# A change to a kernel

A Trainium2 kernel in raw Bass. Each change is traced through the code before it is run; then its result is given, and at the end why.

## The inputs

From the reference program:

~~~python
D_MODEL = 1024
BATCH = 1
SEQ = 256
DEPTH = 2
N_A_LAYERS = DEPTH // 2
N_B_LAYERS = DEPTH - N_A_LAYERS
RET_HEADS = 4
RET_QK_DIM = D_MODEL // RET_HEADS
RET_V_DIM = 2 * RET_QK_DIM
RET_CHUNK = 128
RET_ROT_BASE = 10000.0
ATT_HEADS = 8
ATT_HEAD_DIM = D_MODEL // ATT_HEADS
ROPE_DIM = ATT_HEAD_DIM // 4
ROPE_THETA = 500000.0
MOBA_BLOCK = 256
MOBA_TOPK = 3
MOBA_Q_CHUNK = 32
N_GROUPS = 4
EXPERTS_PER_GROUP = 4
D_EXPERT = D_MODEL // 2
EXPERT_TOPK = 2
NORM_EPS = 1e-6
DEPTH_2 = 4
N_MIXERS = 3
MEM_LEN = 256
EPS = 1e-6
DA_HEADS = 8
DA_QK_DIM = 64
DA_V_DIM = 2 * DA_QK_DIM
Q_BLOCK = 128
REL_BUCKETS = 32
REL_MAX_DIST = 128
HG_EXPAND = 128
HG_HEADS = D_MODEL // HG_EXPAND
HG_V_DIM = D_MODEL // HG_HEADS
HG_CHUNK = 64
SG_CHUNK = 128
SG_GROUPS = 8
SG_WIDTH = D_MODEL
SG_GROUP_DIM = SG_WIDTH // SG_GROUPS
CA_HEADS = 4
CA_HEAD_DIM = D_MODEL // CA_HEADS
D_FF = int(math.ceil(8 * D_MODEL / 3 / 256)) * 256
N_A = (DEPTH_2 + 2) // 3
N_B = (DEPTH_2 + 1) // 3
def setup_inputs(seed=0):
    out = dict(first_inputs(seed))
    for name, value in second_inputs(seed + 1).items():
        if name != "x":
            out[name + "_2"] = value
    return out
def setup_inputs(seed=0):
    import zlib
    import numpy as np
    out = dict(_drawn_inputs(seed))
    spreads = {}
    factors = {'attn_norm': 3.715,
     'router_expert_b': 7.304,
     'norm_cross_2': 8.0,
     'norm_mem_2': 8.0,
     'norm_final_2': 2.796,
     'da_lk1_2': 3.289,
     'da_lk2_2': 5.79,
     'da_subln_2': 3.051,
     'hg_lower_bounds_2': 4.706,
     'hg_onorm_2': 5.927,
     'sg_vnorm_2': 8.0}
    for name, (base, spread) in spreads.items():
        noise = np.random.default_rng([zlib.crc32(name.encode()), seed]).standard_normal(out[name].shape)
        drawn = base * np.exp(spread * noise) if base else spread * noise
        out[name] = __import__('jax').numpy.asarray(drawn.astype(out[name].dtype))
    for name, factor in factors.items():
        out[name] = (out[name] * factor).astype(out[name].dtype)
    return out
~~~

## The kernel

This version passes the check below. Parts that the changes do not touch are left out, as marked.

~~~python
from contextlib import ExitStack
import math
import concourse.bass as bass
import numpy as np
from concourse import mybir
F32 = mybir.dt.float32
F32R = mybir.dt.float32r
U32 = mybir.dt.uint32
ALU = mybir.AluOpType
ACT = mybir.ActivationFunctionType
AX = mybir.AxisListType
P = 128
S = 256
# ... lines 14 to 26 left out
MOE_UNITS = GROUPS * EXPERTS * D_EXPERT // FU
# ... lines 28 to 48 left out
def v_pieces(s):
    first, each = {"cross": (4, (4, 4, 4, 0)), "diff": (4, (2, 2, 2, 2, 2, 2, 0, 0)),
# ... lines 51 to 58 left out
    def __init__(self, kind, count, chunk=0, src="h", blocks=0, width=0, col=0, halves=1, units=0, moe=None,
                 last=False, func="", fused=False, hook=False, early=False, n_heads=0, comps=1, chunks=1, dv=0, causal=False, scale=1.0, which="", layer=0,
                 by_half=False):
        self.kind = kind
        self.wide, self.out, self.down, self.turn, self.norm, self.h, self.soft, self.heads, self.mixed = (
            count[k] for k in COUNTED)
        self.chunk, self.src, self.blocks, self.width, self.col = chunk, src, blocks, width, col
        self.halves, self.units, self.moe, self.last = halves, units, moe, last
# ... lines 67 to 70 left out
def plan():
    c = dict.fromkeys(COUNTED, 0)
    stages = []
    def add(kind, turns="", what=(), **counted):
# ... lines 75 to 80 left out
    def prenorm(src="h"):
        fused = src == "h" and stages[-1].kind in ("setup", "residual", "gated") and stages[-1].moe is None
        add("prenorm", what=dict(src=src, fused=fused), norm=1)
    def turn(src, mode, chunk=0, hook=False, scale=1.0, by_half=False):
        early = stages[-1].kind == "prenorm" and stages[-1].fused or stages[-1].kind == "linear" and src == "norm"
        add("turn", mode, dict(src=src, chunk=chunk, hook=hook, early=early, scale=scale, by_half=by_half))
    def linear(blocks, width, col=0, chunk=0, func=""):
# ... lines 88 to 90 left out
    def gated(units, moe, last=False):
# ... lines 92 to 104 left out
    linear(2, 6144, col=6 * WIDE)
    turn("k rotated", "p", chunk=KC)
    linear(4, 6144, col=8 * WIDE, func="silu")
# ... lines 108 to 115 left out
    linear(2, 3072, col=1024)
    turn("norm", "s", chunk=KC, hook=True)
    add("rope", what=dict(col=1024), mixed=1)
    linear(2, 3072, chunk=KC)
    turn("k roped", "p", chunk=KC)
    add("rope", what=dict(col=0), mixed=1)
    linear(1, 3072, col=2048)
# ... lines 123 to 129 left out
    for layer in range(4):
        prenorm()
        turn("norm", "s", hook=True)
        if layer % 3 == 0:
# ... lines 134 to 138 left out
            else:
                linear(4, 3072)
# ... lines 141 to 143 left out
        elif layer == 1:
            linear(2, 4096, func="silu")
            linear(2, 4096, col=1024, func="sigmoid")
            add("gates", mixed=1)
            linear(1, 4096, col=2048)
            turn("q", "p")
            linear(1, 4096, col=2560)
            turn("gates", "p", chunk=KC)
            linear(2, 4096, col=3072, func="silu")
            add("hgrn", mixed=2)
            turn("y", "s", hook=True)
        else:
            linear(2, 2048, col=1024, func="gelu")
            add("values")
            linear(2, 2048, func="gelu")
# ... lines 159 to 162 left out
        linear(2, 3072, col=1024, chunk=KC)
        turn("norm", "s", hook=True)
        linear(2, 3072)
# ... lines 166 to 171 left out
        gated(FFN_UNITS, None, last=layer == 3)
# ... lines 173 to 175 left out
PLAN, TOTAL = plan()
# ... lines 177 to 185 left out
def issued(at, v):
    return sum(at(w) is not None for w in range(v))
def moe_of(s):
    m = PLAN[PLAN.index(s) + 3]
    return m.moe if m.kind == "gated" else None
def moes_ahead(n):
    return sum(p.kind == "gated" and p.moe is not None and p.wide <= n for p in PLAN)
def after(s):
    return PLAN[PLAN.index(s) + 1]
def lam_init(layer):
    return 0.8 - 0.6 * math.exp(-0.3 * 3 * layer)
def build(nc, dram, out):
    ctx = ExitStack()
    with ctx:
# ... lines 200 to 220 left out
        ident = sb("ident", P)
# ... lines 222 to 234 left out
        bank = [ctx.enter_context(nc.psum_tensor(f"bank{b}", [P, 512], F32)) for b in range(8)]
# ... lines 236 to 249 left out
        def by_chunk(b):
            return b[:, :].rearrange("p (k m) -> p k m", k=4)
# ... lines 252 to 270 left out
        def gathered_bank(e, b):
            return by_chunk(bank[2 + b]) if e < 2 else bank[2 + b][:, :]
# ... lines 273 to 296 left out
        def columns(s, i):
            return slice(s.col, s.col + WIDE) if s.blocks == 1 else bass.ds(s.col + i * WIDE, WIDE)
# ... lines 299 to 302 left out
        used_w, used_d = sem("used_w"), sem("used_d")
        rows0_done = sem("rows0_done")
        taken = [sem("taken0"), sem("taken1")]
# ... lines 306 to 341 left out
        class Way:
            def __init__(self, n):
# ... lines 344 to 350 left out
                self.silu, self.gated, self.turned, self.kept = (
# ... lines 352 to 355 left out
        def down0(s):
            return sum(p.kind == "gated" and p.moe is None for p in PLAN[:PLAN.index(s)]) + 1
        block = ctx.enter_context(nc.Block())
        @block.sync
        def _(sp):
            def load_wide(n, first=False, moes=0, behind=None):
                for p in range(WP):
                    if not first:
                        sp.wait_ge(split_lw, 4 * (n - 1) + p + 1)
                    if behind is not None:
                        sp.wait_ge(used_mw[1], WP * (STEPS * behind + STEPS - 2) + p + 1)
                    src = dram["wide"][bass.ds(n + MOE_UNITS * moes, 1), p, :, :].rearrange("a p n -> p (a n)")
                    sp.dma_start(stage_w[:, p * PIECE:(p + 1) * PIECE], src).then_inc(landed_w[p], 16)
            def load_down(n, first=False):
                for p in range(DP):
# ... lines 371 to 374 left out
                    src = dram["down"][bass.ds(n + 2 * MOE_UNITS, 1), p, :, :].rearrange("a p n -> p (a n)")
                    sp.dma_start(stage_d[:, p * PIECE:(p + 1) * PIECE], src).then_inc(landed_d[p], 16)
            for t in range(T):
                sp.dma_start(hv[:, t, :], dram["x"][t * P:(t + 1) * P, :]).then_inc(x_in[t], 16)
                if t == 0:
                    sp.dma_start(gain[:, :], dram["gains"][0:1, :].broadcast_to([P, D])).then_inc(gain0_in, 16)
                    sp.dma_start(ident[:, :], dram["ident"]).then_inc(ident_in, 16)
# ... lines 382 to 410 left out
            for s in PLAN:
                if s.kind == "residual" and moe_of(s) is not None:
                    m = PLAN[PLAN.index(s) + 3]
                    blocks = 2 * s.halves
                    for i in range(1, blocks):
                        load_wide(s.wide + i, moes=m.moe)
                        if i == s.halves:
                            sp.wait_ge(turned, 4 * PLAN[PLAN.index(s) + 2].turn)
                            load_pair_wide(m, 0, range(1))
                            load_pair_down(m, 0, range(1))
                elif s.kind in ("linear", "residual", "attention"):
                    blocks = 2 * s.halves if s.kind == "residual" else s.blocks
                    moes = moes_ahead(s.wide)
                    if blocks == 1:
                        load_wide(s.wide + 1, moes=moes)
                    else:
                        with sp.Fori(1, blocks + 1) as i:
                            load_wide(s.wide + i, moes=moes)
                elif s.kind == "gated" and s.moe is not None:
# ... lines 430 to 438 left out
                elif s.kind == "gated":
# ... lines 440 to 448 left out
        def _(pool):
# ... lines 450 to 454 left out
            def root(at, n):
                roots[0] += 1
                pool.wait_ge(mean_ready, roots[0])
                nc.gpsimd.tensor_tensor(stat[:, at:at + n], stat[:, at:at + n],
                                        minus_half[:, :].broadcast_to([P, n]), ALU.pow).then_inc(rooted, 1)
            def load_gain(n):
                pool.wait_ge(normed, 2 * n)
                pool.dma_start(gain[:, :], dram["gains"][n:n + 1, :].broadcast_to([P, D])).then_inc(gain_in, 16)
            def setup():
                link(nc.gpsimd.memset(minus_half[:, :], -0.5))
            def load_retention():
                pool.wait_ge(x_in[1], 16)
                pool.wait_ge(landed_w[WP - 1], 16)
                pool.dma_start(qk[:, 0:512], dram["lambdas"].broadcast_to([P, 512])).then_inc(lam_in, 16)
                pool.dma_start(table[:, :], dram["ret_table"]).then_inc(table_in, 16)
            def after_retention(s):
                pool.wait_ge(table_free, 1)
                pool.wait_ge(turned, 4 * (s.turn + 2))
                for dst, src in ((table[:, 0:ONE0 + 1], dram["small_table"]),
                                 (table[:, 1024:1408], dram["head_gains"].broadcast_to([P, 3 * P])),
                                 (proj[:, CUM0:MASK0 + HG_LEVELS * P], dram["hg_consts"]),
                                 (stat[:, 128:168], dram["router_bias"].broadcast_to([P, 2 * ROUTER]))):
                    pool.dma_start(dst, src).then_inc(late_in, 16)
            def skew_bias():
# ... lines 479 to 481 left out
                rows = bias_dram.rearrange("(h a j) -> h a j", h=8, a=1).broadcast_to([8, P, 384])
# ... lines 483 to 488 left out
            for s in PLAN:
                if s.kind in ("prenorm", "between", "finish"):
# ... lines 491 to 497 left out
                elif s.kind == "hgrn":
# ... lines 499 to 504 left out
                elif s.kind == "turn" and s.src == "q rotated":
# ... lines 506 to 511 left out
                elif s.kind in ("prenorm", "between") and s.norm >= 1:
                    load_gain(s.norm + 1)
                if s.kind == "between":
                    pool.dma_start(tv, dram["mem"].rearrange("(t p) d -> p t d", p=P)).then_inc(mem_in, 16)
                    pool.dma_start(stat[:, 128:160], dram["lower_bounds"]).then_inc(lb_in, 16)
                if s.kind == "linear" and s.width == 2048 and s.col:
                    pool.dma_start(proj[:, 4096:5120], dram["sg_w"]).then_inc(sg_w_in, 16)
                    pool.dma_start(proj[:, 5120:6144], dram["sg_gain"].broadcast_to([P, D])).then_inc(sg_w_in, 16)
                    pool.dma_start(stat[:, 128:136], dram["sg_bias"]).then_inc(sg_w_in, 16)
        @block.scalar
        def _(act):
# ... lines 523 to 549 left out
            def square(s, t):
                mem = s.src == "mem"
# ... lines 552 to 559 left out
            def linear(s):
                out_v = pv(s.width)
                func = {"": ACT.Copy, "silu": ACT.Silu, "sigmoid": ACT.Sigmoid, "gelu": ACT.Gelu}[s.func]
                def one(i):
                    act.wait_ge(rows0_done, s.wide + i + 1)
                    act.activation(out_v[:, 0, columns(s, i)], bank[4][:, :], func).then_inc(taken[0], 1)
                    for p in range(WP - 1):
                        if isinstance(i, int) and i == s.blocks - 1 and p == WP - 2:
                            keep_early(s)
                        high_wide(s.wide + 1 + i, p)
                    if s.func:
                        act.wait_ge(used_w, WP * (s.wide + i + 1))
                        act.activation(out_v[:, 1, columns(s, i)], bank[5][:, :], func).then_inc(taken[1], 1)
                    high_wide(s.wide + 1 + i, WP - 1)
                peeled = s.blocks - after(s).early
# ... lines 575 to 579 left out
                if after(s).early:
                    one(peeled)
            def high_router(s):
                m = PLAN[PLAN.index(s) + 3]
                if m.kind == "gated" and m.moe is not None:
# ... lines 585 to 587 left out
            def residual(s):
                nxt = after(s)
# ... lines 590 to 595 left out
                if moe_of(s) is None:
# ... lines 597 to 599 left out
                if after(nxt).early:
                    square(nxt, 1)
                if moe_of(s) is None:
                    high_wide(s.wide + n, WP - 1)
                if not after(nxt).early:
                    square(nxt, 1)
            def keep_early(s):
                if after(s).early:
                    keep_split(after(s).turn, after(s).chunk, range(2))
# ... lines 609 to 611 left out
            def sparse(s):
# ... lines 613 to 642 left out
                def silu(v):
                    for i in range(2):
                        act.wait_ge(used_mw[i], WP * (steps + v + 1))
                    if v:
                        act.wait_ge(way.gated, v)
# ... lines 648 to 658 left out
                for v in range(STEPS):
# ... lines 660 to 664 left out
                    if gather_at(v) is not None:
                        keep_gathered(gather_at(v))
                    if turn_at(v) is not None:
# ... lines 668 to 689 left out
            def gated(s):
# ... lines 691 to 720 left out
                if s.moe is None and after(s).kind == "prenorm":
                    square(after(s), 0)
                    keep_early(after(s))
                    square(after(s), 1)
# ... lines 725 to 735 left out
            def attention(s):
# ... lines 737 to 752 left out
                def keep_probs(j):
# ... lines 754 to 757 left out
                    src = bank[j % 2]
                    if s.causal:
                        act.activation(proj[:, slot:slot + S], src[:, 0:S], ACT.Copy)
                        ins = act.activation(proj[:, slot + 384:slot + 512], src[:, 384:512], ACT.Copy)
                    else:
                        ins = act.activation(proj[:, slot:slot + 512], src[:, :], ACT.Copy)
                    ins.then_inc(probs_kept, 1)
                def after_pieces(pieces):
                    for b, t, p in map(v_piece_of, pieces):
                        if t:
                            high_wide(s.wide + b + 1, p)
                        elif p == WP - 1:
                            act.wait_ge(rows0_done, s.wide + b + 1)
                            act.activation(pv(s.width)[:, 0, s.col + b * WIDE:s.col + (b + 1) * WIDE], bank[6][:, :],
                                           ACT.Copy).then_inc(taken[0], 1)
# ... lines 773 to 777 left out
                first, each = v_pieces(s)
                after_pieces(range(first))
                H = s.n_heads
                for j in range(H):
# ... lines 782 to 787 left out
                    after_pieces(each[j])
# ... lines 789 to 792 left out
                keep_half(after(s), 0)
                if s.comps == 2:
                    take(H - 1)
            def keep_half(s, half):
                a = PLAN[PLAN.index(s) - 1]
                for t in range(T):
                    act.wait_ge(turned, 4 * s.turn + 2 * half + t + 1)
                    scale = table[:, GAIN0 + a.layer:GAIN0 + a.layer + 1] if a.which == "diff" else 1.0
                    act.activation(y_part(xhv, t, half), by_chunk(y_bank(t, half)), ACT.Copy, scale=scale)\
# ... lines 802 to 806 left out
            def hgrn(s):
# ... lines 808 to 820 left out
            for t in range(T):
                square(PLAN[1], t)
            high_wide(0, 0, first=True)
            keep_early(PLAN[1])
            for p in range(1, WP):
                high_wide(0, p, first=True)
            for s in PLAN:
                if s.kind in ("prenorm", "between", "finish") and not s.fused:
                    for t in range(T):
                        square(s, t)
                if s.kind == "turn":
                    if s.src == "q rotated":
# ... lines 833 to 842 left out
                elif s.kind == "prenorm" and s.src == "mem":
                    act.wait_ge(lb_exp, 1)
                    act.activation(stat[:, 128:160], stat[:, 128:160], ACT.Exp).then_inc(lb_exp, 1)
                elif s.kind == "linear":
                    linear(s)
                elif s.kind == "residual":
                    residual(s)
                elif s.kind == "gated":
                    if s.moe is not None:
# ... lines 852 to 862 left out
                    else:
                        gated(s)
# ... lines 865 to 870 left out
                elif s.kind == "values":
                    for t in range(T):
                        act.wait_ge(taken[t], s.out)
                        act.activation(tv[:, t, :], pv(2048)[:, t, 1024:2048], ACT.Square, accum_out=stat[:, t:t + 1])\
                            .then_inc(sg_squared, 1)
                elif s.kind == "hgrn":
                    hgrn(s)
# ... lines 878 to 881 left out
        def _(dve):
# ... lines 883 to 924 left out
            def scale(s, t):
# ... lines 926 to 931 left out
                if s.src == "mem":
# ... lines 933 to 937 left out
                src, dst = tv if s.src == "mem" else hv, hv if s.kind == "between" else yv
                vec.scalar_tensor_tensor(out=dst[:, t, :], in0=src[:, t, :], scalar=stat[:, t:t + 1],
                                         in1=gain[:, :], op0=ALU.mult, op1=ALU.mult).then_inc(normed, 1)
            def last_low(s):
                m = PLAN[PLAN.index(s) - 1]
                if m.kind == "gated" and m.moe is not None:
# ... lines 944 to 954 left out
            def rotate(n, steps):
                x = pv(6144)[:, :, n * 1024:n * 1024 + 1024].rearrange("p t (h a c) -> p t h a c", h=RET_HEADS, a=2)
                x1, x2 = x[:, :, :, 0, :], x[:, :, :, 1, :]
                cos, sin = (table[:, o:o + S].rearrange("p (t h c) -> p t h c", t=T, h=1)
                            .broadcast_to([P, T, RET_HEADS, P]) for o in (1024, 1280))
                a, b = (tmp[:, o:o + 1024].rearrange("p (t h c) -> p t h c", t=T, h=RET_HEADS) for o in (0, 1024))
                for step in steps:
                    if step == 0:
                        dve.wait_ge(table_in, 16)
                        for t in range(T):
                            dve.wait_ge(taken[t], 2 * (n + 1))
# ... lines 966 to 976 left out
            def linear(s):
                out_v = pv(s.width)
                def one(i):
# ... lines 980 to 984 left out
                    for p in range(WP - 1):
                        if isinstance(i, int) and i == s.blocks - 1 and p == WP - 2:
                            keep_early(s)
                        low_wide(s.wide + 1 + i, p)
                    if not s.func:
                        dve.wait_ge(used_w, WP * (s.wide + i + 1))
                        vec.tensor_copy(out_v[:, 1, columns(s, i)], bank[5][:, :]).then_inc(taken[1], 1)
                    low_wide(s.wide + 1 + i, WP - 1)
                peeled = s.blocks - after(s).early
# ... lines 994 to 1001 left out
                if after(s).early:
                    one(peeled)
            def residual(s):
                nxt = after(s)
                def add(t, half, i):
# ... lines 1007 to 1011 left out
                    vec.tensor_tensor(hs, hs, bank[4 + t][:, :], ALU.add).then_inc(taken[t], 1)
                for i in range(2 * s.halves - 1):
                    last = i == s.halves - 1
                    late = WP // 2 if PLAN[PLAN.index(s) - 1].by_half else 0
# ... lines 1016 to 1025 left out
                m = PLAN[PLAN.index(s) + 3]
                if m.kind == "gated" and m.moe is not None:
# ... lines 1028 to 1032 left out
                dve.wait_ge(taken[0], s.out + 2)
# ... lines 1034 to 1036 left out
                dense = moe_of(s) is None
# ... lines 1038 to 1041 left out
                if dense and not after(nxt).early:
                    low_wide(s.wide + 1 + i, WP - 2)
                add(1, 1, i)
                dve.wait_ge(taken[1], s.out + 2)
                signal(h_ready[1], 191)
                if dense:
                    low_wide(s.wide + 1 + i, WP - 2 if after(nxt).early else WP - 1)
                mean(nxt, 1)
                scale(nxt, 1)
                if dense and after(nxt).early:
                    low_wide(s.wide + 1 + i, WP - 1)
            def keep_early(s):
                if after(s).early:
                    keep_split(after(s).turn, after(s).chunk, range(2))
            def route(s):
# ... lines 1057 to 1061 left out
                rank = stat[:, 168:172].rearrange("p (r c) -> p r c", r=1).broadcast_to([P, T * ROWS, 4])
# ... lines 1063 to 1069 left out
                def wide(a):
                    return a.broadcast_to([P, T * ROWS, 4])
# ... lines 1072 to 1087 left out
                link(vec.tensor_tensor(lg, bank[7][:, 0:T * ROUTER].rearrange("p (t n) -> p t n", t=T),
                                       bias.broadcast_to([P, T, ROUTER]), ALU.add))
# ... lines 1090 to 1093 left out
                def chosen(out, a):
                    for t in range(T):
                        ins = vec.tensor_tensor(
                            out[:, t * ALL:(t + 1) * ALL].rearrange("p (g e) -> p g e", g=GROUPS),
                            group_of(t).rearrange("p (g e) -> p g e", e=1).broadcast_to([P, GROUPS, EXPERTS]),
# ... lines 1099 to 1104 left out
                vec.tensor_tensor(pg, lg[:, :, 0:4], m1[:, :, 0:1].broadcast_to([P, T, 4]), ALU.subtract)
# ... lines 1106 to 1119 left out
                for t in range(T):
                    r = tmp[:, RANK0 + t * ALL:RANK0 + t * ALL + 2].rearrange("p (e n) -> p e n", n=1)
                    ins = vec.tensor_tensor(first_picks(t).rearrange("p (e n) -> p e n", e=2),
                                            iota.broadcast_to([P, 2, SLOTS]), r.broadcast_to([P, 2, SLOTS]), ALU.is_equal)
                ins.then_inc(ways[s.moe].picked, 1)
                def weigh():
# ... lines 1126 to 1130 left out
                    then(vec.tensor_tensor(w1, w1, gate[:, :, 0:1].broadcast_to([P, T, 4]), ALU.mult))
                    then(vec.tensor_tensor(w2, w1, dv, ALU.mult))
                    for one, w in ((one1, w1), (one2, w2)):
                        for t in range(T):
                            o = by_group(one, t)
                            ins = vec.tensor_tensor(
                                by_group(key if one is one1 else rest, t), o,
                                w[:, t, :].rearrange("p (g e) -> p g e", e=1).broadcast_to([P, GROUPS, EXPERTS]), ALU.mult)
# ... lines 1139 to 1147 left out
            def sparse(s, weigh):
# ... lines 1149 to 1151 left out
                def pick():
                    for t in range(T):
                        rank = tmp[:, RANK0 + t * ALL:RANK0 + (t + 1) * ALL].rearrange("p (e n) -> p e n", n=1)
                        ins = vec.tensor_tensor(picks(t, 0, ALL * SLOTS).rearrange("p (e n) -> p e n", e=ALL),
                                                iota.broadcast_to([P, ALL, SLOTS]), rank.broadcast_to([P, ALL, SLOTS]),
# ... lines 1157 to 1193 left out
                def gate(v):
# ... lines 1195 to 1197 left out
                    vec.tensor_tensor(qk[:, GATED0 + FU:GATED0 + 2 * FU], qk[:, GATED0:GATED0 + FU],
                                      bank[4 + v % 2][:, FU:2 * FU], ALU.mult).then_inc(way.gated, 1)
# ... lines 1200 to 1203 left out
                for v in range(STEPS):
                    if scatter_at(v) is not None:
# ... lines 1206 to 1211 left out
                    if gather_at(v) is not None:
# ... lines 1213 to 1218 left out
            def every(s, weigh):
# ... lines 1220 to 1222 left out
                with dve.Fori(0, PAIRS) as q:
                    for u in range(HALVES):
                        for i in range(2):
                            n = 2 * u + i
                            for t in range(T):
                                dve.wait_ge(way.silu, 4 * HALVES * q + 2 * n + t + 1)
                                vec.scalar_tensor_tensor(
                                    out=y[:, 512 + t * FU:512 + (t + 1) * FU], in0=y[:, t * FU:(t + 1) * FU],
                                    scalar=comb[:, bass.ds(2 * q + (t * ALL + i), 1)], in1=bank[4 + t][:, FU:2 * FU],
                                    op0=ALU.mult, op1=ALU.mult).then_inc(way.gated, 1)
# ... lines 1233 to 1242 left out
            def gated(s):
                if s.moe is None:
# ... lines 1245 to 1252 left out
            def dense(s):
                def gate(u, t):
# ... lines 1255 to 1257 left out
                    vec.tensor_tensor(o, sl, up, ALU.mult).then_inc(taken[t], 1)
# ... lines 1259 to 1280 left out
                for t in range(T):
                    if t == 0 and s.moe is None:
# ... lines 1283 to 1288 left out
                    if s.moe is None:
                        ins.then_inc(h_ready[t], 1)
                        if after(s).kind == "prenorm":
                            if t:
                                keep_early(after(s))
                            mean(after(s), t)
                            scale(after(s), t)
# ... lines 1296 to 1335 left out
            def rope(s, col, scratch):
                dve.wait_ge(late_in, 64)
                for t in range(T):
                    dve.wait_ge(taken[t], s.out)
                x = pv(3072)[:, :, col:col + 1024].rearrange("p t (h d) -> p t h d", h=8)
                x1, x2 = x[:, :, :, 0:16], x[:, :, :, 16:32]
                cos, sin = (table[:, o:o + 32].rearrange("p (t h c) -> p t h c", t=T, h=1)
                            .broadcast_to([P, T, 8, 16]) for o in (ROPE0, ROPE0 + 32))
# ... lines 1344 to 1350 left out
            def attention(s):
                if s.which == "diff":
                    dve.wait_ge(unskewed, 16)
                    vec.tensor_tensor_reduce(table[:, 0:P], ident[:, :], table[:, 1024 + s.layer * P:1024 + (s.layer + 1) * P],
# ... lines 1355 to 1359 left out
                H, C = s.n_heads, s.comps
                def masked(i):
                    j = i // C
# ... lines 1363 to 1389 left out
                def after_pieces(pieces):
                    for b, t, p in map(v_piece_of, pieces):
                        if t and p == WP - 1:
                            dve.wait_ge(used_w, WP * (s.wide + b + 1))
                            vec.tensor_copy(pv(s.width)[:, 1, s.col + b * WIDE:s.col + (b + 1) * WIDE],
                                            bank[7][:, :]).then_inc(taken[1], 1)
# ... lines 1396 to 1414 left out
                def norm_half(half):
                    dve.wait_ge(rooted, roots[0])
                    n = HEADS0 + 8 * half
                    for t in range(T):
                        o = yv[:, t, half * WIDE:(half + 1) * WIDE].rearrange("p (j d) -> p j d", j=4)
                        r = stat[:, n + 4 * t:n + 4 * t + 4].rearrange("p (j d) -> p j d", d=1).broadcast_to([P, 4, P])
# ... lines 1421 to 1430 left out
                first, each = v_pieces(s)
                after_pieces(range(first))
                for j in range(H):
                    for c in range(C):
                        masked(C * j + c)
                    if C == 2:
# ... lines 1437 to 1445 left out
                    after_pieces(each[j])
                if C == 1:
                    take(H - 2)
                    keep_half(after(s), 0)
                    take(H - 1)
                else:
                    square(H - 3)
                    square(H - 2)
                    keep_half(after(s), 0)
# ... lines 1455 to 1457 left out
            def keep_half(s, half):
                a = PLAN[PLAN.index(s) - 1]
                for t in range(T):
                    dve.wait_ge(kept_h, kept(s.turn) + 2 * half + t + 1)
                    hi, lo, b = y_part(xhv, t, half).bitcast(F32), y_part(xlv, t, half), by_chunk(y_bank(t, half))
# ... lines 1463 to 1476 left out
            def lower_bound():
# ... lines 1478 to 1480 left out
                vec.tensor_tensor(lb, lb, stat[:, 176:184].rearrange("p (k l) -> p k l", l=1)
                                  .broadcast_to([P, 8, 4]), ALU.subtract).then_inc(lb_exp, 1)
# ... lines 1483 to 1485 left out
                link(vec.tensor_tensor(lb, lb, stat[:, 176:184].rearrange("p (k l) -> p k l", l=1)
                                       .broadcast_to([P, 8, 4]), ALU.mult))
# ... lines 1488 to 1495 left out
            def gates(s):
                f = pv(4096)[:, :, 1024:2048]
                lb = table[:, 0:1024].rearrange("p (t n) -> p t n", t=1).broadcast_to([P, T, D])
                keep_bound()
                for t in range(T):
                    dve.wait_ge(taken[t], s.out)
# ... lines 1502 to 1507 left out
            def hgrn(s):
                v = pv(4096)
                at_b = [at_of(b) for b in range(4)]
                for b in range(4):
                    dve.wait_ge(hg_prod, b + 1)
                    vec.tensor_tensor(at_b[b], bank[4 + b][:, :].rearrange("p (n m) -> p n m", n=4),
                                      ident[:, :].rearrange("p (n m) -> p n m", n=1).broadcast_to([P, 4, P]),
                                      ALU.mult).then_inc(hg_kept, 1)
                qf, kf = qk[:, 0:2048], qk[:, 2048:4096]
                for lv in range(HG_LEVELS):
# ... lines 1518 to 1524 left out
                    mask = proj[:, MASK0 + lv * P:MASK0 + (lv + 1) * P].bitcast(U32)\
                        .rearrange("p (n m) -> p n m", n=1).broadcast_to([P, 4, P])
# ... lines 1527 to 1540 left out
                for t in range(T):
                    dve.wait_ge(taken[t], s.out)
                gates = v[:, :, 3072:4096].rearrange("p t (j d) -> p t j d", j=8)
                for t in range(T):
                    ins = vec.tensor_tensor(gates[:, t], gates[:, t], table[:, 1280:1408]
                                            .rearrange("p (j d) -> p j d", j=1).broadcast_to([P, 8, P]), ALU.mult)
# ... lines 1547 to 1560 left out
            def sgu(s):
                u = pv(2048)[:, :, 0:1024]
                for t in range(T):
                    dve.wait_ge(taken[t], s.out)
# ... lines 1565 to 1572 left out
            def tril_mask():
                m = proj[:, CUM0 + (HG_LEVELS + 1) * P:CUM0 + (HG_LEVELS + 2) * P]
                return m.rearrange("p (a t) -> p a t", a=1).broadcast_to([P, 8, P])
            mean(PLAN[1], 0)
            scale(PLAN[1], 0)
# ... lines 1578 to 1580 left out
            keep_early(PLAN[1])
            mean(PLAN[1], 1)
            scale(PLAN[1], 1)
            for p in range(1, WP):
                low_wide(0, p)
            for s in PLAN:
                if s.kind == "prenorm":
# ... lines 1588 to 1590 left out
                    if s.src == "mem":
                        lower_bound()
                elif s.kind == "turn":
                    if s.src == "q rotated":
# ... lines 1595 to 1610 left out
                elif s.kind == "between":
# ... lines 1612 to 1622 left out
                elif s.kind == "linear":
                    linear(s)
                elif s.kind == "residual":
                    residual(s)
                elif s.kind == "gated":
                    gated(s)
                elif s.kind == "retention":
                    retention(s)
                elif s.kind == "attention":
                    attention(s)
                elif s.kind == "hgrn":
                    hgrn(s)
                elif s.kind == "sgu":
# ... lines 1636 to 1641 stand in the diff
                return pe.matmul(o, lo, wh, start=False, stop=stop)
            def piece(o, n, t, p, chunk, start=True, stop=True):
                if t == 0:
                    pe.wait_ge(split_lw, WP * n + p + 1)
                for k in range(KP):
                    c = KP * p + k
                    w, x = slice(c * WIDE, (c + 1) * WIDE), slice(t * P, (t + 1) * P)
# ... lines 1649 to 1654 left out
            def turn_half(s, half):
                a = PLAN[PLAN.index(s) - 1]
# ... lines 1657 to 1662 left out
                for t in range(T):
                    for k in range(4):
                        c = 4 * half + k
                        mm = pe.transpose(y_bank(t, half)[:, k * P:(k + 1) * P], yv[:, t, c * P:(c + 1) * P], ident[:, :])
                    mm.then_inc(turned, 1)
            def block_by_half(n, q, s):
                for half in range(2):
                    for t in range(T):
                        pe.wait_ge(kept_h, kept(s.turn) + 2 * half + t + 1)
                        pe.wait_ge(kept_l, kept(s.turn) + 2 * half + t + 1)
                        if half == 0:
                            pe.wait_ge(taken[t], q)
# ... lines 1675 to 1678 left out
            def wide_block(n, q, chunk, start=True, stop=True):
                for t in range(T):
                    if start and not (isinstance(q, int) and q == 0):
                        pe.wait_ge(taken[t], q)
# ... lines 1683 to 1698 left out
            def turn(m, src, t, ready=None):
                if ready is not None:
# ... lines 1701 to 1704 left out
                for i in range(2):
                    for k in range(4):
                        mm = pe.transpose(bank[2 * t + i][:, k * P:(k + 1) * P],
                                          src[:, t, (4 * i + k) * P:(4 * i + k + 1) * P], ident[:, :])
                    mm.then_inc(turned, 1)
            def outs_of(s, col):
                p = [p for p in PLAN[:PLAN.index(s)] if p.kind == "linear" and p.col <= col < p.col + p.blocks * WIDE][-1]
                return p.out + (col + D - p.col) // WIDE
            def turn_stage(s, inside=False):
                if s.by_half or after(s).kind == "attention" and not inside:
                    return
                ready = {"norm": lambda t: (normed, 2 * s.norm - 1 + t), "q rotated": lambda t: (rotated, 1),
                         "k rotated": lambda t: (rotated, 2), "k roped": lambda t: (mixed, s.mixed),
                         "q roped": lambda t: (mixed, s.mixed), "gates": lambda t: (mixed, s.mixed),
                         "y": lambda t: (mixed, s.mixed - 1 + t), "q": lambda t: (taken[t], outs_of(s, 0)),
                         "k": lambda t: (taken[t], outs_of(s, D))}[s.src]
                width = ([p.width for p in PLAN[:PLAN.index(s)] if p.kind == "linear"] or [D])[-1]
# ... lines 1722 to 1727 stand in the diff
                        pe.wait_ge(kept_h, kept(s.turn) + b + 1)
                        pe.wait_ge(kept_l, kept(s.turn) + b + 1)
                    pending[0, 0] = lambda: keep(0)
                    pending[0, WP // 2] = lambda: keep(1)
                    pending[0, WP - 1] = lambda: turn(s.turn, src, 1, ready(1))
# ... lines 1733 to 1738 stand in the diff
                if n.early:
                    turn(n.turn, yv, 0, (normed, 2 * n.norm - 1))
            def wait_kept(m):
                pe.wait_ge(kept_h, kept(m + 1))
                pe.wait_ge(kept_l, kept(m + 1))
            def linear(s):
                if not pending:
                    wait_kept([p.turn for p in PLAN[:PLAN.index(s)]
                               if p.kind == "turn" and TURNS[p.turn] == "s" and p.chunk == s.chunk][-1])
                first, last = 0, s.blocks - after(s).early
# ... lines 1749 to 1754 left out
                if after(s).early:
                    pending[1, WP - 2] = lambda: turn_early(s)
                    wide_block(s.wide + last, s.out + last, s.chunk)
            def residual(s):
                for half in range(2):
                    for k in range(s.halves):
                        if half and k == s.halves - 1:
                            pending[1, WP - 1] = lambda: turn_early(after(s))
                        if not half and k == 1:
                            wait_kept(PLAN[PLAN.index(s) - 1].turn + 1)
                        if half == 0 and PLAN[PLAN.index(s) - 1].by_half:
                            block_by_half(s.wide, s.out, PLAN[PLAN.index(s) - 1])
                            continue
                        wide_block(s.wide + half * s.halves + k, s.out + half, KC * k, k == 0, k == s.halves - 1)
            def router(s):
# ... lines 1770 to 1775 left out
                        for k in range(4 * b, 4 * b + 4):
                            w = slice(k * ROUTER, (k + 1) * ROUTER)
                            mm = three(bank[6 - t][0:ROUTER, x], hidden_h[:, w], hidden_l[:, w], xhv[:, k, x], xlv[:, k, x],
                                       k == 0, k == KC - 1)
                    mm.then_inc(logits_turned, 1)
                for t in range(T):
                    pe.wait_ge(logits_kept, 2 * s.moe + t + 1)
# ... lines 1783 to 1788 stand in the diff
                sel = [tmp[:, SEL0 + t * ALL:SEL0 + (t + 1) * ALL] for t in range(T)]
                rank = [bank[7][:, 64 + t * ALL:64 + (t + 1) * ALL] for t in range(T)]
                pe.wait_ge(taken[1], s.out)
                pe.matmul(bank[5][:, 0:ALL], ones, sel[0], start=True, stop=False)
                pe.matmul(bank[5][:, 0:ALL], ones, sel[1], start=False, stop=True).then_inc(totaled, 1)
                pe.matmul(rank[0], upto, sel[0], start=True, stop=True)
                pe.matmul(rank[1], upto, sel[1], start=True, stop=False)
                pe.matmul(rank[1], ones, sel[0], start=False, stop=True).then_inc(ranked, 1)
            def sparse(s):
# ... lines 1798 to 1834 left out
                def turn_slots(q, v):
# ... lines 1836 to 1839 left out
                    for t in range(T):
                        mm = pe.transpose(bank[7][:, t * P:(t + 1) * P], picks(t, q * P, P).bitcast(F32), ident[:, :])
# ... lines 1842 to 1849 left out
                def wide(v):
                    q, u = v // HALVES, v % HALVES
                    e = q if q < 2 else q // 2 * 2 + 1
                    if v >= 2:
                        pe.wait_ge(way.gated, v - 1)
                    for p in range(WP):
# ... lines 1856 to 1862 left out
                        if p == 2 and scatter_at(v) is not None:
# ... lines 1864 to 1876 left out
                def turn_hidden(v):
                    pe.wait_ge(way.gated, v + 1)
# ... lines 1879 to 1882 left out
                    for c in range(DP):
                        o = GATED0 + FU + c * P
                        mm = pe.transpose(bank[6][:, c * P:(c + 1) * P], qk[:, o:o + P], ident[:, :])
# ... lines 1886 to 1933 left out
                for v in range(STEPS):
# ... lines 1935 to 1939 left out
                    if gather_at(v) is not None:
                        gather(gather_at(v), v)
                    if turn_at(v) is not None:
# ... lines 1943 to 1946 left out
            def every(s):
                way = ways[s.moe]
                steps = STEPS * s.moe
                def unit(q, u, i):
# ... lines 1951 to 1963 left out
                    pe.wait_ge(way.gated, 2 * (2 * HALVES * q + (n + 1)))
                    for c in range(DP):
                        for t in range(T):
                            mm = pe.transpose(bank[6][:, c * S + t * P:c * S + (t + 1) * P],
                                              y[:, 512 + t * FU + c * P:512 + t * FU + (c + 1) * P], ident[:, :])
# ... lines 1969 to 1984 left out
            def gated(s):
                if s.moe is None:
# ... lines 1987 to 1991 left out
                for t in range(T):
                    pe.wait_ge(taken[t], s.out)
# ... lines 1994 to 1997 left out
            def dense(s):
                def turn_hidden(u):
                    for t in range(T):
                        pe.wait_ge(taken[t], s.out + u + 1)
                    for c in range(DP):
                        for t in range(T):
                            mm = pe.transpose(bank[6][:, c * S + t * P:c * S + (t + 1) * P],
                                              y[:, 512 + t * FU + c * P:512 + t * FU + (c + 1) * P], ident[:, :])
# ... lines 2006 to 2033 left out
                for t in range(T):
                    for p in range(DP):
                        pe.wait_ge(split_ld, DP * (s.down + u) + p + 1)
                        for half in range(2):
                            x = slice(p * S + t * P, p * S + (t + 1) * P)
                            w = slice(p * PIECE + half * WIDE, p * PIECE + (half + 1) * WIDE)
                            mm = three(bank[2 * t + half][:, :], hh[:, x], hl[:, x], high_d[:, w], low_d[:, w],
                                       False, p == DP - 1)
                        if t:
                            mm.then_inc(used_d, 1)
# ... lines 2044 to 2049 stand in the diff
                for t in range(T):
                    pe.wait_ge(taken[t], s.out)
                wait_kept(s.turn - 1)
                def scores(j):
                    if j >= 2:
                        pe.wait_ge(ret_masked, j - 1)
                    b = bank[4 + j % 2]
                    for mt in range(T):
# ... lines 2058 to 2088 left out
            def attention(s):
                v = pv(s.width)
                H, C, dv = s.n_heads, s.comps, s.dv
                first, each = v_pieces(s)
                def fill(pieces):
                    for b, t, p in map(v_piece_of, pieces):
                        if p == 0 and b:
                            pe.wait_ge(taken[t], s.out + b)
                        piece(bank[6 + t], s.wide + b, t, p, s.chunk)
                def scores(i):
                    j, c = i // C, i % C
                    if i >= 2:
                        pe.wait_ge(maxed if s.causal else exped, s.soft + i - 1)
                    else:
                        pe.wait_ge(taken[i], s.out)
                    r = slice(c * 64, (c + 1) * 64) if C == 2 else slice(0, P)
# ... lines 2105 to 2111 left out
                def turn_probs(j):
                    if C == 2:
# ... lines 2114 to 2118 left out
                    for kt in range(T):
                        for t in range(T):
# ... lines 2121 to 2123 left out
                            mm = pe.transpose(bank[j % 2][:, kt * S + t * P:kt * S + (t + 1) * P], e, ident[:, :])
                    mm.then_inc(probs_turned, 1)
                def head(j):
                    pe.wait_ge(probs_kept, s.heads + j + 1)
                    for t in range(T):
                        pe.wait_ge(taken[t], s.out + v_needed(s, j))
# ... lines 2130 to 2138 left out
                                           start=kt == 0, stop=kt == kts[-1])
                    mm.then_inc(head_done, 1)
                if s.which != "moba":
                    fill(range(first - 2))
                turn_stage(PLAN[PLAN.index(s) - 1], inside=True)
                fill(range(first - 2, first))
                wait_kept(s.turn - 1)
                for j in range(H):
# ... lines 2147 to 2156 stand in the diff
                head(H - 1)
            def spread_bound():
                pe.wait_ge(lb_ready, 1)
                for j in range(8):
                    mm = pe.matmul(bank[6 + j // 4][:, (j % 4) * P:(j % 4 + 1) * P],
                                   stat[:, 176 + j:177 + j].broadcast_to([P, P]), ident[:, :], start=True, stop=True)
                    if j % 4 == 3:
                        mm.then_inc(lb_spread, 1)
            def hgrn(s):
                v = pv(4096)
                for t in range(T):
                    pe.wait_ge(taken[t], s.out)
# ... lines 2169 to 2217 left out
            def sgu(s):
                pe.wait_ge(sg_w_ready, 1)
                pe.wait_ge(taken[0], s.out)
                pe.wait_ge(taken[1], s.out)
# ... lines 2222 to 2229 left out
            turn_early(PLAN[1])
            bias_table()
            for s in PLAN:
# ... lines 2233 to 2236 left out
                elif s.kind == "linear":
                    linear(s)
                elif s.kind == "residual":
                    residual(s)
                elif s.kind == "gated":
                    gated(s)
# ... lines 2243 to 2246 left out
                elif s.kind == "hgrn":
                    hgrn(s)
# ... lines 2249 to 2255 left out
    both = np.concatenate([gate.reshape(D, n, FU), up.reshape(D, n, FU)], axis=2)
# ... lines 2257 to 2319 left out
def kernel(**inputs):
# ... lines 2321 to 2335 left out
    arrays = {
        "x": a["x"][0], "mem": a["mem_2"][0], "wide": wide, "down": down, "gains": np.stack(gains),
        "ident": np.eye(P, dtype=f), "ret_table": ret, "small_table": small, "hg_consts": hg, "buckets": buckets,
# ... lines 2339 to 2349 left out
    for name, v in arrays.items():
        arrays[name] = np.ascontiguousarray(v)
        dram[name] = nc.dram_tensor("in_" + name, v.shape, F32, kind="ExternalInput").ap()
# ... lines 2353 to 2356 left out
~~~

## The check

Each version is built for the chip and then run in the instruction-level simulator with its race detector on. The run must end, and the outputs must be finite and agree with the reference within bounds. A version can fail by a data race, a semaphore race, a deadlock, NaN or inf, wrong values, a read of memory that it has not written, or a refusal by the build. The simulator fills memory that was never written with NaN and refuses most reads of bytes that still belong to an earlier tile. The race detector takes semaphore waits and drains, with what follows from them, as order. Queue order serves between TensorE's matmuls and transposes, except in the row-tile case below; on another engine it does not order a compute instruction's write after an earlier compute instruction's read, whatever the distance. It also counts as data races, when nothing orders them, two engines on one PSUM bank and 32-partition quadrant, reads included; two matmuls from different row tiles of one tiling mode into one bank and quadrant; and two Pool instructions in which different Q7 cores both read or both write the same 16 partitions, the cores being counted from each operand's start partition. A wait on an engine's compute instruction covers its earlier compute instructions. Most reads of SBUF or PSUM bytes last written under another tensor's name are refused, padding included.

## Change 1, to the kernel above

~~~diff
--- before.py
+++ after.py
@@ -1636,6 +1636,10 @@
                     sgu(s)
         @block.tensor
         def _(pe):
+            def keep_clock(b, n):
+                for _ in range(n):
+                    pe.matmul(by_chunk(bank[b]), ident[:, :],
+                              ident[:, :].rearrange("p (a n) -> p a n", a=1).broadcast_to([P, 4, P]), start=True, stop=True)
             def three(o, hi, lo, wh, wl, start, stop):
                 pe.matmul(o, hi, wh, start=start, stop=False)
                 pe.matmul(o, hi, wl, start=False, stop=False)
@@ -1722,6 +1726,13 @@
                 src = pv(width)[:, :, 0:1024] if s.src[0] == "q" else \
                     pv(width)[:, :, 1024:2048] if s.src[0] == "k" else yv
                 if not s.early:
+                    p = PLAN[PLAN.index(s) - 2]
+                    if p.kind == "between":
+                        keep_clock(6, 11)
+                    elif p.kind == "gated" and p.moe is not None:
+                        keep_clock(6, 4)
+                    elif PLAN[PLAN.index(s) - 1].kind == "hgrn":
+                        keep_clock(7, 7)
                     turn(s.turn, src, 0, ready(0))
                 if s.hook:
                     def keep(b):
@@ -1733,6 +1744,8 @@
                     pending[1, 0] = lambda: keep(2)
                     pending[1, WP // 2] = lambda: keep(3)
                 else:
+                    if after(s).kind == "gated" and after(s).moe is not None:
+                        keep_clock(7, 4)
                     turn(s.turn, src, 1, ready(1))
             def turn_early(s):
                 n = after(s)
@@ -1783,6 +1796,8 @@
                     mm = pe.transpose(bank[7][:, t * ROUTER:(t + 1) * ROUTER], tmp[0:ROUTER, 1024 + t * P:1024 + (t + 1) * P],
                                       ident[0:ROUTER, 0:ROUTER])
                 mm.then_inc(used_router, 1)
+                pe.wait_ge(taken[0], s.out)
+                keep_clock(4, 3)
                 pe.wait_ge(grouped, s.moe + 1)
                 upto = proj[:, CUM0 + (HG_LEVELS + 1) * P:CUM0 + (HG_LEVELS + 2) * P]
                 ones = table[:, ONE0:ONE0 + 1].broadcast_to([P, P])
@@ -2044,6 +2059,7 @@
                         elif s.moe is None and p == DP - 1:
                             mm.then_inc(down0_done, 1)
                 if s.moe is None and after(s).kind == "prenorm":
+                    keep_clock(7, 2)
                     turn_early(after(s))
             def retention(s):
                 v = pv(6144)
@@ -2147,10 +2163,15 @@
                     for c in range(C):
                         scores(C * j + c)
                     fill(each[j])
+                    if C == 2 and not each[j]:
+                        pe.wait_ge(taken[1], s.out + s.blocks)
+                        keep_clock(7, 1)
                     if j:
                         turn_probs(j - 1)
                     if j >= 2:
                         head(j - 2)
+                pe.wait_ge(taken[1], s.out + s.blocks)
+                keep_clock(7, 2)
                 turn_probs(H - 1)
                 head(H - 2)
                 turn_half(after(s), 0)
~~~

### Trace

1. Hunks in order.
 - `keep_clock(b, n)`: n matmuls, `ident` against `ident` broadcast to [P, 4, P], into all of bank b, `start=True`, with no wait and no increment.
 - `turn_stage`, not early: bank 6 ×11 two stages after `between`, bank 6 ×4 two stages after a MoE, bank 7 ×7 directly after `hgrn`.
 - `turn_stage`, no hook: bank 7 ×4 before the second turn ahead of a MoE.
 - `router`: a wait on `taken[0]` at `s.out`, then bank 4 ×3.
 - `dense`: bank 7 ×2 before `turn_early`.
 - `attention`: inside the loop, a wait on `taken[1]` at `s.out + s.blocks` and bank 7 ×1, where C is 2 and `each[j]` is 0. After the loop, the same wait and bank 7 ×2.

2. Operand legality. `by_chunk(bank[b])` is [P, 4, 128] fp32, which is 512 columns or 2048 bytes, exactly one bank. The stationary operand is [128, 128] and the moving operand 4×128 = 512, the limit the Trainium skill gives for a moving operand. The moving view has partition dim 0 and a zero step in a later dim. The kernel's `spread_bound` also passes a broadcast operand and `ident` to `pe.matmul`. The first caller comes after `turn_early(PLAN[1])`, whose transposes read `ident`, so its bytes are written and observed by then. The shapes agree.

3. Can `start=True` disturb an accumulation? The Trainium skill's PSUM page says it clears the bits of the whole bank over the written quadrants, here all four. So bank b must hold no open group and no unread result. All the dummies use full 128-row, 128-column operands, so there are no different row tiles, and PSUM writes land in issue order. The danger left is a ScalarE or VectorE read of bank b that PE has not observed.

4. Router, bank 4. The residual reads it by `vec.tensor_tensor(hs, hs, bank[4 + t][:, :], ALU.add).then_inc(taken[t], 1)`. The gated stage's `s.out` counts both halves of the preceding residual, and the DVE code itself waits for `taken[0], s.out + 2` within that residual. The new `pe.wait_ge(taken[0], s.out)` therefore covers the last add on bank 4. The router's own products are in `bank[6 - t]`, banks 6 and 5, and the logits are turned into bank 7, where `route` reads `bank[7][:, 0:T * ROUTER]`. Bank 4 touches neither. Can the wait hang? Its increments come from the residual, before routing, and the next lines already wait for `taken[1], s.out`. It cannot.

5. Attention, diff: H = 8, C = 2, first 4, each (2,2,2,2,2,2,0,0). That is 4 + 12 = 16 pieces. With `p == WP - 1` closing each tile and WP = 4, it is 2 blocks × 2 tiles × 4 pieces, so `s.blocks` is 2.
 - j = 0: `fill(each[0])` has pieces, so there is no dummy.
 - j = 5: `fill` issues pieces 14 and 15, the last of block 1. DVE then runs `vec.tensor_copy(..., bank[7][:, :]).then_inc(taken[1], 1)` and reaches `s.out + 2`.
 - j = 6: PE waits for that value, then writes bank 7. The read is ordered.
 - j = 7: the same value, no later reader, then the write.

6. Can the j = 6 wait form a cycle? DVE's copy sits in `after_pieces(each[5])`. It follows the masks of scores 10 and 11, issued at PE's j = 5. `head(3)` has also been issued by the end of j = 5. What the new wait delays is `turn_probs(5)` and `head(4)`. The visible tail, `square(H - 3)`, `square(H - 2)`, points to an offset of three heads in the loop, so j = 5 would need head 2. Lines 1437 to 1445 are left out. Besides, `head(4)` in the same trip waits for `taken[t]` at `s.out + v_needed(s, 4)`. Head 4 starts the second 512 columns of V, so this already asks for block 1. Only `turn_probs(5)` falls between, and DVE's j = 5 copy has no visible dependence on it.

7. Attention, cross: H = 4, C = 1, each (4,4,4,0), 16 pieces again. The after-loop wait needs the copy at DVE's j = 2. PE has then issued scores 3, `turn_probs(2)` and `head(1)`. `head(2)`, issued after the wait and `turn_probs(3)`, needs V columns 512 to 767, block 1, so the same count was already required. No cycle appears. For moba the V row is left out. `s.blocks` is what the sync engine uses, and a full set of pieces makes the increments equal it.

8. Does attention keep anything else in bank 7? `fill` uses `bank[6 + t]`. Probabilities turn into `bank[j % 2]`, and scores 0 and 1 wait on `taken[i]`, which fits banks 4 and 5. `y_bank` and the head output lines are left out. `turn_half(after(s), 0)` comes later on PE, so a y transpose into bank 7 would follow the dummies. This closes as far as printed.

9. Dense, bank 7. Gate and up products are read from banks 4 + t. `turn_hidden` writes `bank[6]` at `c * S + t * P`, with 2 × 256 columns, and the output goes to `bank[2 * t + half]`. Bank 7 is idle there. Its earlier readers fed y, and the residual's matmuls required `kept_h` and `kept_l` of that y, so PE has observed them. One doubt: `spread_bound` leaves unread bounds in banks 6 and 7. DVE collects them through `keep_bound()` in layer 1's `gates`. If PE called it before layer 0's FFN end, the dummy would destroy them. Its call is left out. Layer 0's cross attention fills banks 6 and 7 in between as well, so an early call could not have worked in the passing code. A call between that attention and layer 0's FFN end remains possible only in unseen text.

10. The no-hook turn before a MoE. The order is residual, prenorm, turn, gated. The prenorm is fused and the turn early, so only the bank 7 ×4 dummy runs. The bank's last readers handled V or y, or in the retention its heads, and the residual waited for the kept splits. The router's logits enter bank 7 later, behind it on PE. Closed by `block_by_half`'s and `wait_kept`'s waits.

11. Bank 6 after a MoE or `between`. `turn_hidden` and `every` write transposed hidden values to bank 6, and copies read them. The down matmuls consume the kept copy, so PE must wait for its reader before its last products. The dummies follow those products. The waits are in left-out lines (1886 to 1933, 1969 to 1984). Gathers use banks 2 and up by `gathered_bank`, slot turns use bank 7. No printed line reads bank 6 late.

12. Bank 7 after `hgrn`. DVE reads `bank[4 + b]` and increments `hg_kept`, and PE's value products need those kept matrices, so the mask reads precede them. Could the final output live in bank 7, read for y after the dummies, which stand before `ready(0)`? The turns write banks 0, 1 after y's first tile and 2, 3 after its second. This fits outputs in banks 0 to 3, but lines 2169 to 2217 are left out. It is the least visible spot.

13. Weighing. Every printed reader of a dummied bank is covered by a wait or by a consumer that PE has already waited for, and no new wait asks for a count that a later PE instruction must produce. The riskiest access is bank 7 inside attention, closed by `pe.wait_ge(taken[1], s.out + s.blocks)`. The remaining risk is a PSUM race at the `hgrn` or MoE exit, in unseen lines. The forecast is a pass.

Verdict before the run: it passes the check (chance of passing: 80 in 100).

### Result

The version passed the check. It also gave the right result on a Trainium2 chip.

## Why change 1 passed

A near version failed with a data race:

~~~text
PsumBankConflict: PSUM bank conflict (core 0): PE WRITE(bank7) and the earlier DVE READ(bank7) both use PSUM bank 7, partitions 0-31, and nothing orders them: the earlier instruction is DVE instruction #812 and engine PE is only synchronized with DVE instructions through #807.
Prior Instruction I-8355 : DVE TensorCopy wait:S[used_w]>=152 out=[dt.float32@proj_set+5632:[[12288, 128], [1, 512]]] in=[dt.float32@bank7_set:[[512, 128], [1, 512]]]  update:S[taken1]++1
[cut]
~~~

From that version to this one:

~~~diff
--- before.py
+++ after.py
@@ -1732,5 +1732,5 @@
                     elif p.kind == "gated" and p.moe is not None:
                         keep_clock(6, 4)
-                    elif s.src == "y" and p.kind == "linear":
+                    elif PLAN[PLAN.index(s) - 1].kind == "hgrn":
                         keep_clock(7, 7)
                     turn(s.turn, src, 0, ready(0))
@@ -2171,4 +2171,5 @@
                     if j >= 2:
                         head(j - 2)
+                pe.wait_ge(taken[1], s.out + s.blocks)
                 keep_clock(7, 2)
                 turn_probs(H - 1)
~~~

The weak point is the dummy `keep_clock(7, 2)` after the attention loop. It overwrites bank 7 with no wait of its own. `fill` puts V's second row tile there, and DVE copies it out with `vec.tensor_copy(..., bank[7][:, :]).then_inc(taken[1], 1)`.

The near version lacked `pe.wait_ge(taken[1], s.out + s.blocks)` before that call. Its message shows a DVE TensorCopy from bank 7 that increments `taken1`, unordered with a PE write. The copy's output offset is 5632 = 3072 + 2048 + 512: row tile 1, V block 1. `used_w` >= 152 = 4 × (36 + 2) gives `s.wide` = 36, likely cross attention; the message names no stage.

There C = 1, so the wait inside the loop is skipped. The last pieces are filled at j = 2. At j = 3 PE issues `turn_probs(2)` and `head(1)`, which needs only V block 0. `head(2)`, the first to need block 1, follows the dummies. Only the added wait orders the copy first.

For diff, the wait at j = 6 already covers it. The deciding rule, one PSUM bank and quadrant for two engines only with an order between them, stands in the message and in the Trainium skill's PSUM page. The changed `hgrn` condition is not tied to this message.

The trace in hindsight. The forecast was right. Steps 5 to 7 decided it: they put V's last copy before the dummies and showed that the new wait makes no cycle.

Step 7 tested the wait only for deadlock, although its own numbers show that cross attention depends on it: `head(2)`, the first head needing block 1, is issued after the dummies.

Steps 6, 8, 9, 11 and 12 rested partly on left-out lines: DVE's loop order, the `y_bank` map, the call of `spread_bound()`, the bank 6 copies and the `hgrn` outputs. Step 10's account of bank 7's last readers was partly assumed. The pass settles for the simulator that none of these doubts is a race or a hang in this version on the paths that ran; the chip run gave the right result as well.

To carry over. When a dummy matmul is added to a PSUM bank, find the last copy out of that bank in each variant of the stage, and check that PE has waited for that copy's own count, or for a count that covers that copy, before the dummy. A wait that a later head makes comes too late.
